# A change to a kernel

A Trainium2 kernel in raw Bass. Each change is traced through the code before it is run; then its result is given, and at the end why.

## The inputs

From the reference program:

~~~python
D_MODEL = 1024
BATCH = 1
SEQ = 256
DEPTH = 2
EPS = 1e-6
D_FF = 2816
CONV_WIDTH = 4
D_RG = D_MODEL // 2
RG_BLOCKS = 8
RG_C = 8.0
ML_HEADS = 4
D_ML = D_MODEL // 2
ML_HEAD_DIM = D_ML // ML_HEADS
ML_CHUNK = 128
D_AB_IN = 2 * D_RG + 4 * D_ML + 2 * ML_HEADS
NSA_HEADS = 16
NSA_GROUPS = 4
NSA_HEAD_DIM = 64
NSA_KV = NSA_GROUPS * NSA_HEAD_DIM
NSA_WIDTH = NSA_HEADS * NSA_HEAD_DIM
CMP_BLOCK = 32
CMP_STRIDE = 16
CMP_HIDDEN = 256
SEL_BLOCK = 64
SEL_TOPN = 8
WINDOW = 256
NSA_QBLOCK = 64
NSA_BRANCHES = 3
D_NSA_IN = NSA_WIDTH + 6 * NSA_KV + NSA_BRANCHES * NSA_HEADS
FORCED_SCORE = 1e6
N_EVEN = (DEPTH + 1) // 2
N_ODD = DEPTH // 2
PLE_DIM = 256
Q_BLOCK = 128
MLA_HEADS = 8
MLA_Q_LORA = 384
MLA_KV_LORA = 256
MLA_NOPE = 64
MLA_ROPE = 32
MLA_V = 64
MLA_QK = MLA_NOPE + MLA_ROPE
ROPE_THETA = 10000.0
GDN_HEADS = 4
GDN_DK = 128
GDN_DV = 128
GDN_CONV = 4
GDN_CHUNK = 64
GDN_KW = GDN_HEADS * GDN_DK
GDN_VW = GDN_HEADS * GDN_DV
GDN_CONV_CH = 2 * GDN_KW + GDN_VW
def setup_inputs(seed=0):
    out = dict(first_inputs(seed))
    for name, value in second_inputs(seed + 1).items():
        if name != "x":
            out[name + "_2"] = value
    return out
def setup_inputs(seed=0):
    import zlib
    import numpy as np
    out = dict(_drawn_inputs(seed))
    spreads = {}
    factors = {'rg_b_r': 8.0,
     'rg_b_i': 8.0,
     'ml_conv_b': 3.748,
     'ml_b_i': 200.0,
     'nsa_pe_k': 5.193,
     'nsa_k_b1': 8.0,
     'nsa_v_b1': 5.232,
     'nsa_b_gate': 2.873,
     'ln_ffn1_2': 3.174,
     'mla_q_a_norm_2': 8.0,
     'mla_kv_a_norm_2': 6.59,
     'mla_q_norm_2': 8.0,
     'mla_k_norm_2': 8.0,
     'gdn_out_norm_2': 10.957,
     'dsa_q_norm_2': 99.048,
     'dsa_k_norm_2': 31.201,
     'dsa_kidx_norm_2': 49.915,
     'ln_ffn2_2': 3.887,
     'ln_ple_2': 161.804}
    for name, (base, spread) in spreads.items():
        noise = np.random.default_rng([zlib.crc32(name.encode()), seed]).standard_normal(out[name].shape)
        drawn = base * np.exp(spread * noise) if base else spread * noise
        out[name] = jnp.asarray(drawn.astype(out[name].dtype))
    for name, factor in factors.items():
        out[name] = (out[name] * factor).astype(out[name].dtype)
    return out
~~~

## The kernel

This version passes the check below. Parts that the changes do not touch are left out, as marked.

~~~python
import numpy as np
import concourse.bass as bass
from concourse import mybir
from collections import namedtuple
from contextlib import ExitStack
F32 = mybir.dt.float32
I32 = mybir.dt.int32
R32 = mybir.dt.float32r
ALU = mybir.AluOpType
ACT = mybir.ActivationFunctionType
AX = mybir.AxisListType
MUL, ADD, SUB, MAX, MIN = ALU.mult, ALU.add, ALU.subtract, ALU.max, ALU.min
# ... lines 13 to 18 left out
EPS = 1e-6
# ... lines 20 to 28 left out
    both = lambda r: plain(f"nsa_kw1.{r}", 1024) + plain(f"nsa_vw1.{r}", 1024)
# ... lines 30 to 50 left out
    at, out = 0, {}
# ... lines 52 to 57 left out
        self.at, self.sem, self.names = {}, {}, []
# ... lines 59 to 66 left out
    def wait_ge(self, *names):
        for name in names if self.e is not None else ():
            sem, val = self.b.at[name]
            if self.met.get(sem, 0) < val:
                self.met[sem] = val
                self.e.wait_ge(self.b.sem[sem], val)
# ... lines 73 to 77 left out
    def done(self, inst, inc, sem=None, by=1):
# ... lines 79 to 88 left out
    def tt(self, out, a, b, op, inc=None, back=1):
        self.hold(back)
        self.done(self.e and self.e.tensor_tensor(out, a, b, op), inc)
    def ts(self, out, a, s1, s2, op0, op1, inc=None, back=1):
        self.hold(back)
        if s2 is None:
            self.done(self.e and self.e.tensor_scalar(out, a, s1, None, op0), inc)
        else:
            self.done(self.e and self.e.tensor_scalar(out, a, s1, s2, op0, op1), inc)
    def stt(self, out, a, s, b, op0, op1, inc=None, back=1):
        self.hold(back)
        self.done(self.e and self.e.scalar_tensor_tensor(out, a, s, b, op0, op1), inc)
    def cp(self, out, a, inc=None, back=1):
        self.hold(back)
        self.done(self.e and self.e.tensor_copy(out, a), inc)
    def rec(self, out, a, inc=None, back=1):
        self.hold(back)
        self.done(self.e and self.e.reciprocal(out, a), inc)
    def red(self, out, a, op, inc=None, back=1, negate=False):
        self.hold(back)
        self.done(self.e and self.e.tensor_reduce(out, a, AX.X, op, negate=negate), inc)
    def scan(self, out, a, b, init, op0, op1, inc=None, back=1):
        self.hold(back)
        self.done(self.e and self.e.tensor_tensor_scan(out, a, b, init, op0, op1), inc)
    def sumsq(self, junk, a, acc, inc=None, back=1):
        self.hold(back)
        self.done(self.e and self.e.tensor_tensor_reduce(out=junk, in0=a, in1=a, scale=1.0, scalar=0.0, op0=MUL, op1=ADD,
                                                         accum_out=acc), inc)
    def least(self, out, a, b, scale, acc, inc=None, back=1):
# ... lines 118 to 120 left out
    def set(self, out, v, inc=None, back=1):
        self.hold(back)
        self.done(self.e and self.e.memset(out, v), inc)
    def max8(self, out, a, inc=None, back=1):
        self.hold(back)
        self.done(self.e and self.e.max(out, a), inc)
    def strike(self, out, m, a, v, inc=None, back=1):
# ... lines 128 to 131 left out
    def rsqrt1(self, y, x, t, inc=None):
        self.tt(t, y, y, MUL)
        self.stt(t, t, 0.5, x, MUL, MUL)
        self.stt(y, t, 1.5, y, SUB, MUL, inc=inc)
    def rsqrt(self, y, x, t, inc=None):
        self.rsqrt0(y, x)
        for k in range(3):
            self.rsqrt1(y, x, t, inc=inc if k == 2 else None)
    def dma(self, dst, src, sem, inc=None):
        self.done(self.e and self.e.dma_start(dst, src), inc, sem, 16)
class Scal(Lane):
    def act(self, out, a, f, inc=None, back=1, **kw):
        self.hold(back)
        self.done(self.e and self.e.activation(out, a, f, **kw), inc)
    def dma(self, dst, src, sem, inc=None):
        self.done(self.e and self.e.dma_start(dst, src), inc, sem, 16)
class Mats(Lane):
    def mm(self, out, l, r, start, stop, inc=None):
# ... lines 150 to 152 left out
    def tr(self, out, a, ident, inc=None):
# ... lines 154 to 156 left out
    def mm3(self, out, lh, ll, rh, rl, start, stop, inc=None):
# ... lines 158 to 165 left out
        self.q, self.ends, self.before = list(range(len(self.aps))), [()] * len(self.aps), {}
# ... lines 167 to 169 left out
        self.before[use] = self.ends[k]
        return use
    def free(self, use):
        return self.before[use]
    def give(self, use, *ends):
        k = self.where[use]
        self.q.append(k)
        self.ends[k] = ends
# ... lines 178 to 180 left out
def build(nc, wts, vecs, rows4, rowb, cons, rgw, xin, out):
    ctx = ExitStack()
    with ctx:
        sb = lambda n, s, dt=F32: ctx.enter_context(nc.sbuf_tensor(n, s, dt))
        VO, NV = offsets(VEC)
        RO, NR = offsets(ROW)
        CO, NC = offsets(CON)
# ... lines 188 to 193 left out
        vt, rt, ct = sb("vt", [128, NV]), sb("rt", [128, NR]), sb("ct", [128, NC])
        r4, r0 = sb("r4", [4, 4]), sb("r0", [4, 128])
        small = sb("small", [128, 1024])
        work = sb("work", [128, NW])
        ps = Banks([ctx.enter_context(nc.psum_tensor(f"ps{i}", [128, 512], F32))[:, :] for i in range(8)])
        book = Book()
        def v3(ap, a):
            return ap.rearrange("p (a b) -> p a b", a=a)
        def fl(ap):
            return ap.rearrange("p a b -> p (a b)")
        def over(ap, n, m):
            return ap.unsqueeze(1).to_broadcast([ap.shape[0], n, m])
        def each(ap, n, m):
            return ap.unsqueeze(2).to_broadcast([ap.shape[0], n, m])
# ... lines 208 to 211 left out
        vec = lambda n, a=0, b=None: vt[:, VO[n][0] + a:VO[n][0] + (VO[n][1] if b is None else b)]
        row = lambda n: rt[:, RO[n][0]:RO[n][0] + RO[n][1]]
        con = lambda n: ct[:, CO[n][0]:CO[n][0] + CO[n][1]]
        hs = lambda h: slice(h * 128, h * 128 + 128)
# ... lines 216 to 241 left out
        def ahead(name, n=2):
            q = POS[name] + n
            return WHOLE[q] if q < len(WHOLE) else None
# ... lines 245 to 282 left out
        def hi(A, name, which=None):
# ... lines 284 to 291 left out
        def lo(E, name, which=None):
            for part in (parts(name) if which is None else which) if name else ():
                if part in parts(name) and f"{name}:lo{part}" not in E.mine and on_pool(name, part) == E.pool:
                    wh, wl, w = cut(name, part)
                    E.wait_ge(f"{name}:hi{part}")
                    E.tt(wl, w, wh.bitcast(F32), SUB, inc=f"{name}:lo{part}")
# ... lines 298 to 301 left out
        def cm_pe(P, piece, t, head=None, between=None):
# ... lines 303 to 318 left out
        def tms_pe(P, pieces, nk, n, t, between=None, head=None):
# ... lines 320 to 352 left out
        def in_dve(V, t, q, src, back=1):
            V.wait_ge(f"{t}.yh{q}")
            V.tt(XL[:, 2 * q:2 * q + 2, :], src[:, 2 * q:2 * q + 2, :], XH[:, 2 * q:2 * q + 2, :].bitcast(F32), SUB,
                 inc=f"{t}.yl{q}", back=back)
# ... lines 357 to 394 left out
        n_ss, n_x, n_r, n_h, n_t, n_q, n_s4, n_s5, n_f = sm(2), sm(2), sm(2), sm(2), sm(2), sm(2), sm(4), sm(4), sm(2)
# ... lines 396 to 466 left out
            def act(A):
                norm.act(A)
                for n in range(2):
                    for i in range(2):
                        A.wait_ge(f"{t}.gx{i}{n}")
                        A.act(SQ4[:, n, i, :], quarter(n, i), ACT.Square, accum_out=n_s5[:, 2 * n + i:2 * n + i + 1],
                              inc=f"{t}.sq2" if n and i else None)
# ... lines 474 to 499 left out
        def row_pe(P, t, use=None):
            bank = use or ps.take(f"{t}.rb")
            P.wait_ge(f"{t}.dg", *ps.free(bank))
            P.mm(ps[bank][:, 0:256], ONES, DG, True, True, inc=f"{t}.rb")
            if use is None:
                ps.give(bank, f"{t}.rbe")
        def row_dve(V, t, use=None):
            V.wait_ge(f"{t}.rb")
            V.cp(RB, ps[use or f"{t}.rb"][:, 0:256], inc=f"{t}.rbe")
        def softplus_dve(V, t, step, dst, x, t1, t2, t3, inc=None):
# ... lines 510 to 870 left out
        def ab_mixer(prev):
# ... lines 872 to 890 left out
            NC, COL = sm(8), sm(16)
# ... lines 892 to 1055 left out
            def silu_of(A, piece):
                D = place[piece[:-2]][1]
                d = D[:, 2 * int(piece[-1]):2 * int(piece[-1]) + 2, :]
                A.wait_ge(f"{piece}.cv")
                A.act(d, d, ACT.Silu, inc=f"{piece}.si")
# ... lines 1061 to 1160 left out
            def rows_dve(V, piece, dst):
                V.wait_ge(piece)
                V.tt(dst, v3(ps[piece], 2), over(RB, 2, 256), MUL, inc=f"{piece}.e")
# ... lines 1164 to 1180 left out
            def back_lo_dve(V, i):
                V.wait_ge(f"ab.yhb{i}")
                V.tt(XL[:, 4:8, hs(i)], YB[:, :, hs(i)], XH[:, 4:8, hs(i)].bitcast(F32), SUB, inc=f"ab.ylb{i}")
# ... lines 1184 to 1314 left out
        def nsa_mixer(prev):
# ... lines 1316 to 1320 left out
            QT = v3(buf(2048), 8)
# ... lines 1322 to 1629 left out
            def dve(V):
# ... lines 1631 to 1677 left out
                for i in range(2):
# ... lines 1679 to 1689 left out
                    V.wait_ge(f"nsa.ce{i}")
# ... lines 1691 to 1709 left out
        def even_mixer(prev):
# ... lines 1711 to 1720 left out
            OYf, VT = at(0, 2048), at(6144, 1024).rearrange("p (i h e) -> p i h e", i=2, h=8)
            OY = v3(OYf, 8)
            QT, KT = v3(at(2048, 2048), 8), v3(at(4096, 2048), 8)
# ... lines 1724 to 1740 stand in the diff
            s4, (x20, y20, t20) = sm(4), [sm(20) for _ in range(3)]
            pair = lambda ap: v3(ap, 2)
            GA, G, BE, g1, g2, g3 = [sm(8) for _ in range(6)]
            CE, EE = sm(16), sm(16)
            BR, KBC, KDC = [sm(8) for _ in range(3)]
            xx, RQK, t32, spe = sm(32), sm(32), sm(32), sm(2)
            KP, KP2, ka, kb = v3(sm(64), 2), v3(sm(64), 2), v3(sm(32), 2), v3(sm(32), 2)
            QS, GL = sm(8), [sm(8), sm(8)]
            RN = y20[:, 4:20]
            RK = RN[:, 8:16]
# ... lines 1751 to 1755 left out
            cos, sin = v3(con("cos"), 2), v3(con("sin"), 2)
# ... lines 1757 to 1763 left out
            def kv_pe(P):
# ... lines 1765 to 1767 left out
                for kts in (range(2), range(2, 8)):
                    for i in range(2):
                        P.wait_ge(*ps.free(f"ev.kv{i}"))
                        for kt in kts:
                            P.wait_ge(f"ev_kv:lo{kt // 3}", f"{t}.xl{kt // 2}", *(("ev_ab:lo",) if kt == 0 else ()))
# ... lines 1773 to 1778 left out
            def rows_pe(P):
                ps.take("ev.gc")
                P.wait_ge("ev.g", *ps.free("ev.gc"))
                P.mm(ps["ev.gc"][:, 0:8], bdT, G, True, True)
# ... lines 1783 to 1789 stand in the diff
                P.mm(ps["ev.bc"][:, 0:8], ONES[0:4, :], dnb[0:4, :], True, True, inc="ev.bc")
                ps.give("ev.bc", "ev.bce")
            def sums_pe(P, n):
                D = KSQ if n else QSQ
# ... lines 1794 to 1803 left out
            def sums_turn_pe(P):
                ps.take("ev.dn")
                P.wait_ge("ev.drc", *ps.free("ev.dn"))
                for i in range(2):
                    P.tr(ps["ev.dn"][:, i * 8:i * 8 + 8], SR[:, hs(i)], IDN[0:8, 0:8], inc="ev.dn" if i else None)
                ps.give("ev.dn", "ev.dne")
            def latents_pe(P):
# ... lines 1811 to 1817 stand in the diff
                    ps.give(use, f"ev.ct{j}")
# ... lines 1819 to 1833 left out
            def blocks_cast_pe(P, use, D, i, end, *needs):
                blocks_pe(P, use, end, lambda h, e, r, c: (con("mask4")[0:4, h * 128 + 64 * e:h * 128 + 64 * e + 64],
# ... lines 1836 to 1842 stand in the diff
                        *((f"ev_g{'kv'[n]}.{q}.si" for q in range(2))))
# ... lines 1844 to 1847 left out
            def beta_pe(P):
                ps.take("ev.bt")
                P.wait_ge("ev.br", "ev.gr", *ps.free("ev.bt"))
                P.tr(ps["ev.bt"][0:96, 256:384], GR2, IDN)
                for i in range(2):
                    P.tr(ps["ev.bt"][0:4, hs(i)], BR[:, i * 4:i * 4 + 4], IDN, inc="ev.bt" if i else None)
# ... lines 1854 to 1859 stand in the diff
                    for q in range(2):
                        use = f"ev.{name}{i}{q}.t"
                        ps.take(use)
                        P.wait_ge(f"ev.kr{i}" if name == "kt" else "ev.qr", *ps.free(use))
# ... lines 1864 to 1895 left out
            def side_pe(P, n):
                if n == 0:
# ... lines 1898 to 1903 stand in the diff
                    ps.take(piece)
# ... lines 1905 to 1913 left out
            def chunk_pe(P, n):
# ... lines 1915 to 1927 left out
                if n:
                    P.wait_ge(f"ev.qg{i}")
# ... lines 1930 to 1940 left out
            def back_pe(P, n, i):
                piece, use = f"{t}_w{n}.1", f"{t}.w{n}{i}"
                wh, wl = wide(piece)
                for j in range(4):
                    ws = slice(j * 512, j * 512 + 512)
                    P.wait_ge(f"{piece}:lo{j // 2}", f"ev.ylb{i}")
                    P.mm3(ps[use], XH[:, 4 + j, hs(i)], XL[:, 4 + j, hs(i)], wh[:, ws], wl[:, ws], False, j == 3,
                          inc=(piece if i else f"{piece}:i0") if j == 3 else f"{piece}:a" if i and j == 1 else None)
# ... lines 1949 to 1970 stand in the diff
                        ps.take(use)
                        P.wait_ge("ev_kvup:ld", "ev.ct4", *ps.free(use))
                        for kt in range(2):
# ... lines 1974 to 1998 stand in the diff
                    solved_pe(P, i)
# ... lines 2000 to 2019 left out
            def taps_act(A, piece):
                D, n = place[piece[:-2]]
                q = int(piece[-1])
                A.wait_ge(f"{piece}.e")
                for u in range(2):
                    c = 2 * q + u
                    A.act(D[:, c, :], XP[:, c, 4:260], ACT.Copy, scale=cw(n)(3, c), inc=f"{piece}.di" if u else None, back=1 + u)
            def silu_of(A, piece):
                D, _ = place[piece[:-2]]
                d = D[:, 2 * int(piece[-1]):2 * int(piece[-1]) + 2, :]
                A.wait_ge(f"{piece}.cv")
                A.act(d, d, ACT.Silu, inc=f"{piece}.si")
# ... lines 2032 to 2035 left out
            def side_act(A, n):
                if n <= 10 and n % 2:
# ... lines 2038 to 2049 stand in the diff
                          inc=f"ev.ve{i}" if h == 3 else None, back=8)
            def heads_act(A, name, DT):
                for i in range(2):
# ... lines 2053 to 2059 stand in the diff
                A.wait_ge(f"ev.bo{i}")
                for h in range(4):
                    A.act(VB[i][:, hs(h)], ps[f"ev.bo{i}"][:, hs(h)], ACT.Square, scale=QS[:, i * 4 + h:i * 4 + h + 1],
                          accum_out=sq[:, i * 4 + h:i * 4 + h + 1], inc=f"ev.bos{i}" if h == 3 else None, back=4 if h else 1)
# ... lines 2064 to 2072 left out
            def act(A):
                A.wait_ge("ev_ab:ld", gone(ahead("ev_kv", -2), 2))
# ... lines 2075 to 2079 left out
                for i in range(2):
                    A.wait_ge("ev_kv" if i else "ev_kv:i0")
# ... lines 2082 to 2088 left out
                hi(A, ahead("ev_gk.0"))
# ... lines 2090 to 2153 stand in the diff
                        A.wait_ge(f"ev.kw{i}{e}")
# ... lines 2155 to 2158 left out
                in_act(A, t, 0, OY, "ev.ot3", "ev_z.1")
# ... lines 2160 to 2169 stand in the diff
                q = int(piece[-1])
                V.wait_ge(piece)
                V.tt(XP[:, 2 * q:2 * q + 2, 4:260], v3(ps[piece], 2), over(RB, 2, 256), MUL, inc=f"{piece}.e")
            def taps_dve(V, piece):
                D, n = place[piece[:-2]]
                q = int(piece[-1])
                V.wait_ge(f"{piece}.di")
# ... lines 2177 to 2181 left out
            def level_dve(V, lv):
                for i in range(2):
# ... lines 2184 to 2187 left out
                    V.tt(U[i], U[i], ps[f"ev.xu{lv}{i}"][:, 0:256], SUB, inc=f"ev.ut{lv + 1}{i}", back=2 if lv < 5 else 1)
# ... lines 2189 to 2195 stand in the diff
                elif n <= 10 and n % 2 == 0:
# ... lines 2197 to 2202 stand in the diff
                V.ts(x8[:, o], sq[:, o], 1.0 / 128, EPS, MUL, ADD)
# ... lines 2204 to 2206 left out
            def gate_dve(V, q):
                V.wait_ge(f"ev_z.{q}")
                V.tt(v3(ZZ[:, q * 512:q * 512 + 512], 2), v3(ps[f"ev_z.{q}"], 2), over(RB, 2, 256), MUL, inc=f"ev_z.{q}.e")
# ... lines 2210 to 2215 stand in the diff
                i, e = n // 2, n % 2
                r = slice(64 * e, 64 * e + 64)
                if n:
                    V.wait_ge(f"ev.ws{n}")
# ... lines 2220 to 2225 stand in the diff
                elif n < 3:
# ... lines 2227 to 2230 left out
            def dve(V):
                gq, gk = row("mla_q_norm_2"), row("mla_k_norm_2")
                for q in range(1, 5):
                    norm.dve(V, q)
                    if q == 1:
# ... lines 2236 to 2258 stand in the diff
                V.set(GR2[:, 64:96], 1.0, inc="ev.gr")
                rows_dve(V, "ev_gk.0")
                lo(V, ahead("ev_gk.0"))
# ... lines 2262 to 2354 stand in the diff
                    V.cp(T[i], ps[f"ev.uv{i}"], inc=f"ev.uu{i}")
                chunk_dve(V, 0)
# ... lines 2357 to 2376 stand in the diff
                        V.wait_ge(f"{t}_w{n}.1" + ("" if i else ":i0"))
                        V.tt(xv, ps[f"{t}.w{n}{i}"], xv, ADD, inc=f"{t}.x{i}{n}")
                        if i == 1 and n == 0:
                            lo(V, ahead(f"{t}_w0.1"), (0, 1))
# ... lines 2381 to 2387 stand in the diff
                for lv in range(6):
                    for i in range(2):
                        G_.wait_ge(f"ev.b{i}.e")
                        if lv:
                            G_.wait_ge(f"ev.am{lv - 1}{i}")
                        if lv == 1:
                            G_.wait_ge(f"ev.ut1{i}")
                        G_.tt(v3(AM[i], 4), v3(ATm[i], 4), over(LEV[:, lv, :], 4, 64), MUL, inc=f"ev.lv{lv}{i}")
            return Stage(pe, act, dve, pool)
        def odd_mixer(prev):
# ... lines 2398 to 2403 left out
            KT, VV, QT, SQ, DK = v3(buf(512), 2), v3(buf(512), 2), v3(buf(2048), 8), buf(2560), buf(512)
            OT = v3(buf(2048), 8)
            SM, PT, st = v3(buf(4 * 384), 4), v3(buf(2 * 384), 2), sm(32)
            WR, WI, m8, r2 = v3(sm(64), 8), v3(sm(16), 2), [sm(8), sm(8)], sm(2)
            x2, y2, t2, table = sm(2), sm(2), sm(2), sm(1)
            x20, RN, t20 = sm(20), sm(20), sm(20)
# ... lines 2410 to 2427 left out
            def index_sums_pe(P):
                ps.take("od.k2")
                P.wait_ge("od.kx2", *ps.free("od.k2"))
# ... lines 2431 to 2456 left out
            def sums_pe(P, use, tiles, first=True):
# ... lines 2458 to 2476 left out
            def key_scale_pe(P):
                ps.take("od.kr")
                P.wait_ge("od.dk", *ps.free("od.kr"))
                P.mm(ps["od.kr"], ONES, DK, True, True, inc="od.kr")
                ps.give("od.kr", "od.kn")
            def added_pe(P, n, i):
                wi, use = v3(raw("pl_i_1"), 2), f"pl1.pi{n}{i}"
                ps.take(use)
                P.wait_ge("pl_p_1:ld", "pl_i_1:ld", *ps.free(use))
# ... lines 2486 to 2539 left out
            def act(A):
                A.wait_ge("od_kx:ld")
# ... lines 2542 to 2842 left out
def _layout(inp):
    D = 1024
# ... lines 2845 to 2892 left out
    o["ev_gq"], o["ev_gk"], o["ev_gv"] = [tiles(w[:, 672:1184])], [tiles(w[:, 1184:1696])], [tiles(w[:, 1696:2208])]
# ... lines 2894 to 2903 left out
    at = 0
# ... lines 2905 to 2969 left out
~~~

## The check

Each version is built for the chip and then run in the instruction-level simulator with its race detector on. The run must end, and the outputs must be finite and agree with the reference within bounds. A version can fail by a data race, a semaphore race, a deadlock, NaN or inf, wrong values, a read of memory that it has not written, or a refusal by the build. The simulator fills memory that was never written with NaN and refuses most reads of bytes that still belong to an earlier tile.

## Change 1, to the kernel above

~~~diff
--- before.py
+++ after.py
@@ -1724,17 +1724,18 @@
             Q3, K3, V3 = v3(at(7168, 1024), 4), v3(at(14336, 1024), 4), v3(at(15360, 1024), 4)
             KBG, VB, KD, XX, T = [two_(a) for a in (8192, 9216, 10240, 13312, 15360)]
             ATm, QKM, XB4, U, TB4, AM = [[at(a + 512 * i, 256) if a != 11264 else at(a + 256 * i, 256) for i in range(2)]
-                                         for a in (11264, 12288, 13312, 14336, 15360, 16384)]
+                                         for a in (11264, 12288, 13312, 12544, 13568, 16384)]
             LEV, BD, ID = v3(at(11776, 384), 6), at(12160, 64), at(12224, 64)
             WT, S_ = two_(2048), at(3072, 512)
             SZ, ZZ = v3(at(4096, 1024), 4), at(5120, 1024)
-            XP, T4 = v3(at(16384, 1040), 4), v3(at(12288, 1024), 4)
+            XP = v3(at(16384, 1040), 4)
             KSQ, QSQ = at(8192, 1024), at(9216, 1024)
             SM, PT = v3(at(17408, 1152), 3), v3(at(18560, 768), 2)
             QR, KR = at(17792, 1536).rearrange("p (i h d) -> p i h d", i=2, h=8), at(0, 1536).rearrange("p (i h d) -> p i h d", i=2, h=8)
-            R = [at(1536, 256)[0:4, :], at(1792, 256)[0:4, :], at(17424, 256)[0:4, :]]
+            R = [at(1536, 256)[0:4, :], at(1792, 256)[0:4, :], at(16640, 256)[0:4, :]]
             CQ, CT, CK = v3(at(2048, 768), 2), v3(at(2816, 1280), 5), v3(at(5632, 512), 2)
-            junk, SQ2, SR = at(2816, 384), at(4096, 1536), at(10240, 256)[0:8, :]
+            junk, SR = at(2816, 384), at(10240, 256)[0:8, :]
+            SQK, SQQ, SQT = at(4096, 512), [at(8192, 768), at(8960, 768)], at(9728, 512)
             KA = v3(at(19328, 80), 2)
             TQ, GR2 = [v3(sm(32), 2) for _ in range(4)], sm(96)
             GC, BC = sm(1), sm(8)
@@ -1783,7 +1784,7 @@
                 P.mm(ps["ev.gc"][:, 8:16], con("blk"), G, True, True)
                 for i in range(2):
                     P.mm(ps["ev.gc"][0:4, 128 + i * 128:256 + i * 128], G[:, i * 4:i * 4 + 4], bdT, True, True, inc="ev.gc" if i else None)
-                ps.give("ev.gc", "ev.r2", "ev.ce")
+                ps.give("ev.gc", "ev.r0", "ev.ce")
             def consts_pe(P):
                 ps.take("ev.bc")
                 P.wait_ge(*ps.free("ev.bc"))
@@ -1811,7 +1812,7 @@
                 for j in (3, 4, 0, 1, 2):
                     use = f"ev.lt{j}"
                     ps.take(use)
-                    P.wait_ge("ev.cn", *ps.free(use))
+                    P.wait_ge(*(f"ev{'_q.e' if j < 3 else '.kve'}{i}" for i in range(2)), *ps.free(use))
                     D, o = (CQ, j * 128) if j < 3 else (CK, (j - 3) * 128)
                     for i in range(2):
                         P.tr(ps[use][:, hs(i)], D[:, i, o:o + 128], IDN, inc=use if i else None)
@@ -1836,7 +1837,7 @@
                                                            D[:, i * 128 + 64 * e:i * 128 + 64 * e + 64]), *needs)
             def decay_pe(P):
                 for i in range(2):
-                    blocks_cast_pe(P, f"ev.g{i}", R[0], i, f"ev.gx{i}", "ev.r2")
+                    blocks_cast_pe(P, f"ev.g{i}", R[0], i, f"ev.gx{i}", "ev.r0")
             def turn4_pe(P, n, i):
                 D = (K3, V3)[n]
                 four_pe(P, f"ev.t{'kv'[n]}{i}", f"ev.{'kv'[n]}e{i}", lambda o, h, inc: P.tr(o, D[:, h, hs(i)], IDN, inc),
@@ -1854,6 +1855,7 @@
                 ps.give("ev.bt", "ev.r1")
             def strength_pe(P, i):
                 blocks_cast_pe(P, f"ev.b{i}", R[1], i, f"ev.b{i}.e", "ev.r1")
+            def reach_pe(P, i):
                 cast_pe(P, f"ev.e{i}", R[2][:, hs(i)], f"ev.qg{i}", "ev.r2")
             def heads_pe(P, name, D):
                 for i in range(2):
@@ -1898,6 +1900,10 @@
                     level_pe(P, 0, 0)
                 elif n <= 10:
                     level_pe(P, (n + 1) // 2, (n + 1) % 2)
+                if n in (5, 9):
+                    reach_pe(P, n // 9)
+                if n >= 7:
+                    turn4_pe(P, (n - 7) % 2, (n - 7) // 2)
             def gate_pe(P, q, u):
                 piece = f"ev_z.{q}"
                 if not u:
@@ -1949,22 +1955,23 @@
                 ps.give(use, f"{t}.x{i}{n}")
             def results_pe(P, i):
                 four_pe(P, f"ev.oy{i}", f"ev.oye{i}", lambda o, h, inc: P.tr(o, KBG[i][:, hs(h)], IDN, inc), f"ev.on{i}")
+            def second_pe(P):
+                sums_pe(P, 0)
+                decay_pe(P)
+                sums_turn_pe(P)
             def pe(P):
                 kv_pe(P)
-                row_pe(P, t)
-                cm_pe(P, "ev_gk.0", t)
+                cm_pe(P, "ev_gk.0", t, between=lambda P: row_pe(P, t))
                 consts_pe(P)
                 cm_pe(P, "ev_gk.1", t)
                 cm_pe(P, "ev_gq.0", t)
                 cm_pe(P, "ev_gq.1", t)
-                rows_pe(P)
                 tms_pe(P, ("ev_q",), 8, 384, t)
                 cm_pe(P, "ev_gv.0", t)
                 sums_pe(P, 1)
-                sums_pe(P, 0)
-                decay_pe(P)
-                sums_turn_pe(P)
-                cm_pe(P, "ev_gv.1", t, between=latents_pe)
+                latents_pe(P)
+                rows_pe(P)
+                cm_pe(P, "ev_gv.1", t, between=second_pe)
                 for i in range(2):
                     for hf in range(2):
                         use = f"ev.ku{i}{hf}"
@@ -1974,25 +1981,22 @@
                             P.mm(ps[use], CT[:, 3 + kt, hs(i)], wkv[:, kt, hf * 512:hf * 512 + 512], kt == 0, kt == 1,
                                  inc=("ev_kvup" if i and hf else use) if kt else None)
                         ps.give(use, f"{use}.e")
+                beta_pe(P)
                 for i in range(2):
                     inner_pe(P, i)
                 for i in range(2):
                     for hf in range(2):
                         use = f"ev.qu{i}{hf}"
                         ps.take(use)
-                        P.wait_ge("ev_qup:ld", *ps.free(use))
+                        P.wait_ge("ev_qup:ld", "ev.ct2", *ps.free(use))
                         for kt in range(3):
                             P.mm(ps[use][:, 0:384], CT[:, kt, hs(i)], wq[:, kt, hf * 384:hf * 384 + 384], kt == 0, kt == 2,
                                  inc=("ev_qup" if i and hf else use) if kt == 2 else None)
                         ps.give(use, f"{use}.e")
                 for i in range(2):
-                    turn4_pe(P, 0, i)
-                    turn4_pe(P, 1, i)
-                beta_pe(P)
-                for i in range(2):
                     strength_pe(P, i)
+                heads_pe(P, "kt", KR)
                 heads_pe(P, "qt", QR)
-                heads_pe(P, "kt", KR)
                 att_pe(P, t, jobs, 3, SM, PT, side_pe)
                 gate_pe(P, 0, 0)
                 for i in range(2):
@@ -2038,12 +2042,15 @@
                     level_act(A, (n + 1) // 2)
                 if n in (1, 3, 5, 7):
                     hi(A, f"ev_z.{n // 4}", (n // 2 % 2,))
-            def scaled4_act(A, i):
+                if n >= 7:
+                    (values4_act if n % 2 == 0 else keys4_act)(A, (n - 7) // 2)
+            def keys4_act(A, i):
                 A.wait_ge(f"ev.tk{i}", "ev.kbc")
                 for h in range(4):
                     A.act(KBG[i][:, hs(h)], ps[f"ev.tk{i}"][:, hs(h)], ACT.Copy, scale=KBC[:, i * 4 + h:i * 4 + h + 1], back=8 if h else 1)
                     A.act(KD[i][:, hs(h)], ps[f"ev.tk{i}"][:, hs(h)], ACT.Copy, scale=KDC[:, i * 4 + h:i * 4 + h + 1],
                           inc=f"ev.ke{i}" if h == 3 else None, back=8)
+            def values4_act(A, i):
                 A.wait_ge(f"ev.tv{i}")
                 for h in range(4):
                     A.act(VB[i][:, hs(h)], ps[f"ev.tv{i}"][:, hs(h)], ACT.Copy, scale=BE[:, i * 4 + h:i * 4 + h + 1],
@@ -2053,7 +2060,7 @@
                     for q in range(2):
                         use = f"ev.{name}{i}{q}.t"
                         kw = dict(scale=GC[0:96, :]) if name == "kt" else {}
-                        A.wait_ge(use, "ev.qr")
+                        A.wait_ge(use)
                         A.act(DT[0:96, 4 * q:4 * q + 4, hs(i)], v3(ps[use][0:96, :], 4), ACT.Copy,
                               inc=f"ev.{name}{i}{q}" if i + q < 2 else f"ev.{name}1", **kw)
             def result_act(A, i):
@@ -2090,64 +2097,69 @@
                 taps_act(A, "ev_gk.0")
                 softplus_act(A, t, 2, g1, g2, g3)
                 hi(A, ahead("ev_gk.1"))
+                hi(A, ahead("ev_gq.0"))
                 taps_act(A, "ev_gk.1")
                 silu_of(A, "ev_gk.0")
+                hi(A, ahead("ev_gq.1"))
                 for i in range(2):
                     A.act(junk[:, 0:256], CK[:, i, :], ACT.Square, accum_out=s4[:, 2 + i:3 + i])
                     A.act(junk[:, 0:32], KA[:, i, 0:32], ACT.Square, accum_out=spe[:, i:i + 1], inc="ev.spe" if i else None)
-                hi(A, ahead("ev_gq.0"))
                 taps_act(A, "ev_gq.0")
                 silu_of(A, "ev_gk.1")
-                hi(A, ahead("ev_gq.1"))
-                taps_act(A, "ev_gq.1")
-                silu_of(A, "ev_gq.0")
                 A.wait_ge("ev_gk.0.si", "ev_gk.1.si")
                 A.act(KSQ, fl(K3), ACT.Square, inc="ev.sq1")
-                hi(A, ahead("ev_q"))
+                hi(A, ahead("ev_q"), (0,))
+                taps_act(A, "ev_gq.1")
+                for i in range(2):
+                    A.wait_ge("ev_q" if i else "ev_q:i0")
+                    A.act(CQ[:, i, :], ps[f"ev_q/{i}"][:, 0:384], ACT.Copy, scale=n_r[:, i:i + 1], inc=f"ev_q.e{i}")
+                    A.act(junk, CQ[:, i, :], ACT.Square, accum_out=s4[:, i:i + 1], inc="ev.lat" if i else None)
+                silu_of(A, "ev_gq.0")
+                hi(A, ahead("ev_q"), (1,))
                 silu_of(A, "ev_gq.1")
                 A.wait_ge("ev_gq.0.si", "ev_gq.1.si")
                 A.act(QSQ, fl(Q3), ACT.Square, inc="ev.sq0")
                 A.wait_ge("ev.ce")
-                A.act(R[0], ps["ev.gc"][0:4, 128:384], ACT.Copy)
-                A.act(R[2], ps["ev.gc"][0:4, 128:384], ACT.Exp, inc="ev.r2")
-                A.act(EE, CE, ACT.Exp, inc="ev.ee")
+                A.act(R[0], ps["ev.gc"][0:4, 128:384], ACT.Copy, inc="ev.r0")
+                taps_act(A, "ev_gv.0")
+                for j in (3, 4, 0, 1, 2):
+                    g = vec("mla_q_a_norm_2")[:, j:j + 1] if j < 3 else vec("mla_kv_a_norm_2")[:, j - 3:j - 2]
+                    A.wait_ge(f"ev.lt{j}")
+                    A.act(CT[:, j, :], ps[f"ev.lt{j}"][:, 0:256], ACT.Copy, scale=g, inc=f"ev.ct{j}")
                 for i in range(2):
                     A.wait_ge(f"ev.g{i}")
                     for h in range(4):
                         c = slice(64 * h, 64 * h + 64)
                         A.act(XB4[i][:, c], ps[f"ev.g{i}"][:, c], ACT.Relu, scale=-1.0, bias=CE[:, i * 4 + h:i * 4 + h + 1],
                               inc=f"ev.gx{i}" if h == 3 else None, back=4 if h else 1)
-                    A.act(XB4[i], XB4[i], ACT.Exp, scale=-1.0, inc=f"ev.xe{i}")
-                taps_act(A, "ev_gv.0")
-                for j in (3, 4, 0, 1, 2):
-                    g = vec("mla_q_a_norm_2")[:, j:j + 1] if j < 3 else vec("mla_kv_a_norm_2")[:, j - 3:j - 2]
-                    A.wait_ge(f"ev.lt{j}")
-                    A.act(CT[:, j, :], ps[f"ev.lt{j}"][:, 0:256], ACT.Copy, scale=g, inc=f"ev.ct{j}")
                 silu_of(A, "ev_gv.0")
                 taps_act(A, "ev_gv.1")
+                A.wait_ge("ev.y20")
                 for i in range(2):
                     for hf in range(2):
                         b3 = v3(ps[f"ev.ku{i}{hf}"], 4)
                         A.wait_ge("ev_kvup" if i and hf else f"ev.ku{i}{hf}")
-                        A.act(KR[:, i, 4 * hf:4 * hf + 4, 0:64], b3[:, :, 0:64], ACT.Copy, back=2)
-                        A.act(VT[:, i, 4 * hf:4 * hf + 4, :], b3[:, :, 64:128], ACT.Copy, inc=f"ev.ku{i}{hf}.e", back=2)
+                        A.act(KR[:, i, 4 * hf:4 * hf + 4, 0:64], b3[:, :, 0:64], ACT.Copy, scale=y20[:, 2 + i:3 + i], back=2)
+                        A.act(VT[:, i, 4 * hf:4 * hf + 4, :], b3[:, :, 64:128], ACT.Copy, scale=y20[:, 2 + i:3 + i], inc=f"ev.ku{i}{hf}.e", back=2)
                     if i:
-                        silu_of(A, "ev_gv.1")
                         A.wait_ge("ev.rd10")
-                    A.act(v3(SQ2[:, 0:512], 8), KR[:, i, :, 0:64], ACT.Square, inc=f"ev.s21{i}")
-                for i in range(2):
-                    for hf in range(2):
-                        A.wait_ge("ev_qup" if i and hf else f"ev.qu{i}{hf}")
-                        A.act(QR[:, i, 4 * hf:4 * hf + 4, :], v3(ps[f"ev.qu{i}{hf}"][:, 0:384], 4), ACT.Copy, inc=f"ev.qu{i}{hf}.e", back=2)
-                    A.wait_ge("ev.rd00" if i else "ev.rd11")
-                    A.act(v3(SQ2[:, 512:1280], 8), QR[:, i, :, :], ACT.Square, inc=f"ev.s20{i}")
+                    A.act(v3(SQK, 8), KR[:, i, :, 0:64], ACT.Square, inc=f"ev.s21{i}")
                 A.wait_ge("ev.bt")
                 A.act(GC[0:96, :], ps["ev.bt"][0:96, 256:257], ACT.Copy)
                 A.act(R[1], ps["ev.bt"][0:4, 0:256], ACT.Copy, inc="ev.r1")
-                for i in range(2):
-                    scaled4_act(A, i)
+                silu_of(A, "ev_gv.1")
+                for i in range(2):
+                    A.act(XB4[i], XB4[i], ACT.Exp, scale=-1.0, inc=f"ev.xe{i}")
+                A.act(EE, CE, ACT.Exp, inc="ev.ee")
+                A.act(R[2], R[0], ACT.Exp, inc="ev.r2")
+                for i in range(2):
+                    for hf in range(2):
+                        A.wait_ge("ev_qup" if i and hf else f"ev.qu{i}{hf}")
+                        A.act(QR[:, i, 4 * hf:4 * hf + 4, :], v3(ps[f"ev.qu{i}{hf}"][:, 0:384], 4), ACT.Copy, scale=y20[:, i:i + 1],
+                              inc=f"ev.qu{i}{hf}.e", back=2)
+                    A.act(v3(SQQ[i], 8), QR[:, i, :, :], ACT.Square, inc=f"ev.s20{i}")
+                heads_act(A, "kt", KT)
                 heads_act(A, "qt", QT)
-                heads_act(A, "kt", KT)
                 att_act(A, t, jobs, 3, SM, PT, st, side_act)
                 for i in range(2):
                     for e in range(2):
@@ -2160,10 +2172,12 @@
                 in_act(A, t, 1, OY, "ev.ot3", back=2)
                 hi(A, ahead("ev_z.1"))
                 gate_act(A, 1)
+                hi(A, ahead("ev_w0.0"), (0,))
                 result_act(A, 1)
+                hi(A, ahead("ev_w1.0"), (0,))
                 back_act(A, 0)
-                hi(A, ahead("ev_w0.0"))
-                hi(A, ahead("ev_w1.0"))
+                hi(A, ahead("ev_w0.0"), (1,))
+                hi(A, ahead("ev_w1.0"), (1,))
                 back_act(A, 1)
                 last_act(A, t)
             def rows_dve(V, piece):
@@ -2189,7 +2203,7 @@
             def side_dve(V, n):
                 if n == 0:
                     for i in range(2):
-                        V.wait_ge(f"ev.lv0{i}", "ev.tv1")
+                        V.wait_ge(f"ev.lv0{i}")
                         V.tt(v3(U[i], 4), over(ID, 4, 64), v3(AM[i], 4), SUB, inc=f"ev.ut1{i}")
                         V.wait_ge(f"ev.am0{i}")
                         V.tt(v3(TB4[i], 4), over(ID, 4, 64), v3(ps[f"ev.am0{i}"][:, 0:256], 4), SUB, inc=f"ev.tt1{i}", back=2)
@@ -2197,6 +2211,13 @@
                     level_dve(V, n // 2)
                 if n in (2, 4, 6, 8):
                     lo(V, f"ev_z.{(n - 1) // 4}", ((n - 1) // 2 % 2,))
+                if n in (6, 10):
+                    reach_dve(V, n // 10)
+            def reach_dve(V, i):
+                q3, b = Q3[:, :, hs(i)], v3(ps[f"ev.e{i}"], 4)
+                V.wait_ge(f"ev.e{i}")
+                V.cp(v3(GL[i], 2), b[:, :, 63:128:64].rearrange("p h e -> p e h"))
+                V.tt(q3, q3, b, MUL, inc=f"ev.qg{i}")
             def result_dve(V, i):
                 o = slice(4 * i, 4 * i + 4)
                 V.wait_ge(f"ev.bos{i}")
@@ -2210,6 +2231,7 @@
             def back_dve(V, i):
                 V.wait_ge("ev.zt1", f"ev.oy{i}")
                 V.stt(OY[:, 4:8, hs(i)], v3(ps[f"ev.oy{i}"], 4), vec("gdn_out_norm_2"), SZ[:, :, hs(i)], MUL, MUL, inc=f"ev.oye{i}")
+            def back_lo_dve(V, i):
                 V.wait_ge(f"ev.yhb{i}")
                 V.tt(XL[:, 4:8, hs(i)], OY[:, 4:8, hs(i)], XH[:, 4:8, hs(i)].bitcast(F32), SUB, inc=f"ev.ylb{i}")
             def chunk_dve(V, n):
@@ -2220,6 +2242,9 @@
                     V.tt(XX[i][r, :], T[i][r, :], ps[f"ev.ws{n}"][r, :], SUB, inc=f"ev.vn{n}")
                 else:
                     V.cp(XX[i][r, :], T[i][r, :], inc="ev.vn0")
+                if n == 2:
+                    in_dve(V, t, 0, OY)
+                    in_dve(V, t, 1, OY, back=2)
                 if n == 0:
                     V.wait_ge("ev.ks0")
                     V.cp(S_, ps["ev.ks0"], inc="ev.st0")
@@ -2236,23 +2261,11 @@
                         lo(V, "ev_kv", (2,))
                     if q == 3:
                         lo(V, "ev_gk.0", (0,))
+                V.set(XP[:, :, 0:4], 0.0, inc="ev.z")
+                lo(V, ahead("ev_kv"), (1,))
                 row_dve(V, t)
-                V.set(XP[:, :, 0:4], 0.0)
-                a1, a2 = over(gq[:, 64:80], 2, 16), over(gq[:, 80:96], 2, 16)
-                for k, (tab, g) in enumerate(((cos, a1), (sin, a2), (cos, a2), (sin, a1))):
-                    V.tt(TQ[k], tab, g, MUL, back=2)
-                lo(V, ahead("ev_kv"), (1,))
-                V.wait_ge("ev.ka0", "ev.ka1")
-                V.tt(KP, KA[:, :, 0:32], over(gk[:, 64:96], 2, 32), MUL)
-                k1, k2 = KP[:, :, 0:16], KP[:, :, 16:32]
-                V.tt(ka, k2, sin, MUL)
-                V.tt(kb, k1, sin, MUL, back=2)
-                V.tt(KP2[:, :, 0:16], k1, cos, MUL, back=3)
-                V.tt(KP2[:, :, 16:32], k2, cos, MUL, back=4)
-                V.tt(KP2[:, :, 0:16], KP2[:, :, 0:16], ka, SUB, back=2)
-                V.tt(KP2[:, :, 16:32], KP2[:, :, 16:32], kb, ADD, back=2)
                 lo(V, ahead("ev_kv"))
-                V.wait_ge("ev.bce")
+                V.wait_ge("ev.bce", "ev.ka0", "ev.ka1")
                 V.tt(pair(GA), KA[:, :, 32:36], over(BC[:, 0:4], 2, 4), ADD)
                 softplus_dve(V, t, 0, G, GA, g1, g2, g3)
                 V.tt(GR2[:, 0:64], gq[:, 0:64], gk[:, 0:64], MUL)
@@ -2262,93 +2275,88 @@
                 softplus_dve(V, t, 1, G, GA, g1, g2, g3)
                 taps_dve(V, "ev_gk.0")
                 lo(V, ahead("ev_gk.1"))
+                rows_dve(V, "ev_gk.1")
+                V.wait_ge("ev.be")
+                V.ts(BE, BE, 1.0, 0.5, ADD, MUL)
+                lo(V, ahead("ev_gq.0"))
+                taps_dve(V, "ev_gk.1")
+                V.wait_ge("ev_gk.0.di")
+                rows_dve(V, "ev_gq.0")
+                lo(V, ahead("ev_gq.1"))
+                taps_dve(V, "ev_gq.0")
+                V.wait_ge("ev_gk.1.di")
+                rows_dve(V, "ev_gq.1")
+                lo(V, ahead("ev_q"), (0,))
                 softplus_dve(V, t, 2, G, GA, g1, g2, g3)
                 V.tt(pair(G), pair(G), over(BC[:, 4:8], 2, 4), MUL, inc="ev.g")
-                V.wait_ge("ev.be")
-                V.ts(BE, BE, 1.0, 0.5, ADD, MUL)
-                rows_dve(V, "ev_gk.1")
-                taps_dve(V, "ev_gk.1")
-                lo(V, ahead("ev_gq.0"))
-                V.wait_ge("ev_gk.0.di")
-                rows_dve(V, "ev_gq.0")
-                taps_dve(V, "ev_gq.0")
-                lo(V, ahead("ev_gq.1"))
-                V.wait_ge("ev_gk.1.di")
-                rows_dve(V, "ev_gq.1")
+                taps_dve(V, "ev_gq.1")
+                lo(V, ahead("ev_q"), (1,))
+                V.wait_ge("ev_gq.0.di")
+                rows_dve(V, "ev_gv.0")
                 V.wait_ge("ev.gc")
                 V.cp(CE[:, 0:8], ps["ev.gc"][:, 0:8])
                 V.stt(CE[:, 8:16], ps["ev.gc"][:, 8:16], 64.0, CE[:, 0:8], MUL, SUB, inc="ev.ce")
-                taps_dve(V, "ev_gq.1")
-                lo(V, ahead("ev_q"))
-                V.wait_ge("ev.spe")
-                for i in range(2):
-                    V.wait_ge("ev_q" if i else "ev_q:i0")
-                    V.ts(CQ[:, i, :], ps[f"ev_q/{i}"][:, 0:384], n_r[:, i:i + 1], None, MUL, None, inc=f"ev_q.e{i}")
-                    V.sumsq(junk, CQ[:, i, :], s4[:, i:i + 1])
+                taps_dve(V, "ev_gv.0")
                 V.wait_ge("ev.dr")
                 V.cp(SR, ps["ev.dr"][0:8, 0:256], inc="ev.drc")
+                V.wait_ge("ev.lat", "ev.spe")
                 V.ts(x20[:, 0:2], s4[:, 0:2], 1.0 / 384, EPS, MUL, ADD)
                 V.ts(x20[:, 2:4], s4[:, 2:4], 1.0 / 256, EPS, MUL, ADD, back=2)
                 V.wait_ge("ev.dn")
                 V.ts(x20[:, 4:20].rearrange("p (n i h) -> p n i h", n=2, i=2),
                      ps["ev.dn"][:, 0:16].rearrange("p (i n h) -> p n i h", i=2, n=2), 1.0, EPS, MUL, ADD, inc="ev.dne", back=3)
-                V.rsqrt(y20, x20, t20)
-                for i in range(2):
-                    V.ts(CK[:, i, :], CK[:, i, :], y20[:, 2 + i:3 + i], None, MUL, None, back=1 + i)
-                    V.ts(CQ[:, i, :], CQ[:, i, :], y20[:, i:i + 1], None, MUL, None, inc="ev.cn" if i else None, back=2)
-                V.wait_ge("ev_gq.0.di")
-                rows_dve(V, "ev_gv.0")
-                taps_dve(V, "ev_gv.0")
+                V.rsqrt(y20, x20, t20, inc="ev.y20")
+                V.tt(BR, BE, RK, MUL, inc="ev.br")
                 V.wait_ge("ev_gq.1.di")
                 rows_dve(V, "ev_gv.1")
                 V.ts(QS, RN[:, 0:8], 128.0 ** -0.5, None, MUL, None)
-                V.tt(BR, BE, RK, MUL, inc="ev.br")
-                V.wait_ge("ev.ee")
-                V.tt(KDC, EE[:, 8:16], RK, MUL)
-                V.tt(KBC, BR, EE[:, 0:8], MUL, inc="ev.kbc")
+                taps_dve(V, "ev_gv.1")
+                for i in range(2):
+                    V.wait_ge(f"ev.s21{i}")
+                    o = slice(16 + i * 8, 24 + i * 8)
+                    V.red(xx[:, o], v3(SQK, 8), ADD, inc=f"ev.rd1{i}")
+                    V.ts(xx[:, o], xx[:, o], spe[:, i:i + 1], None, ADD, None)
+                kk = slice(16, 32)
+                V.ts(xx[:, kk], xx[:, kk], 1.0 / 96, EPS, MUL, ADD)
+                V.rsqrt(RQK[:, kk], xx[:, kk], t32[:, kk])
                 for i in range(2):
                     V.wait_ge(f"ev.xe{i}", "ev.blocks")
                     for h in range(4):
                         c = slice(64 * h, 64 * h + 64)
                         V.stt(XB4[i][:, c], XB4[i][:, c], RK[:, i * 4 + h:i * 4 + h + 1], BD, MUL, MUL, back=4 if h else 1)
-                taps_dve(V, "ev_gv.1")
-                for i in range(2):
-                    V.wait_ge(f"ev.s21{i}")
-                    o = slice(16 + i * 8, 24 + i * 8)
-                    V.red(xx[:, o], v3(SQ2[:, 0:512], 8), ADD, inc=f"ev.rd1{i}")
-                    V.ts(xx[:, o], xx[:, o], spe[:, i:i + 1], None, ADD, None)
                 for i in range(2):
                     V.wait_ge(f"ev.k2{i}")
                     V.tt(ATm[i], XB4[i], ps[f"ev.k2{i}"][:, 0:256], MUL, inc=f"ev.at{i}")
                     V.wait_ge(f"ev.qk{i}")
                     V.tt(QKM[i], XB4[i], ps[f"ev.qk{i}"][:, 0:256], MUL, inc=f"ev.qkm{i}")
-                for i in range(2):
-                    V.wait_ge(f"ev.s20{i}")
-                    V.red(xx[:, i * 8:i * 8 + 8], v3(SQ2[:, 512:1280], 8), ADD, inc=f"ev.rd0{i}")
+                V.wait_ge("ev.kp")
+                for i in range(2):
+                    rk = RQK[:, 16 + i * 8:24 + i * 8]
+                    V.tt(KR[:, i, :, 64:96], over(KP2[:, i, :], 8, 32), each(rk, 8, 32), MUL, back=1 + i)
+                    V.tt(KR[:, i, :, 0:64], KR[:, i, :, 0:64], each(rk, 8, 64), MUL, inc=f"ev.kr{i}", back=2)
+                V.wait_ge("ev.ee")
+                V.tt(KDC, EE[:, 8:16], RK, MUL)
+                V.tt(KBC, BR, EE[:, 0:8], MUL, inc="ev.kbc")
+                for i in range(2):
+                    V.wait_ge(f"ev.b{i}")
+                    V.tt(ATm[i], ATm[i], ps[f"ev.b{i}"][:, 0:256], MUL, inc=f"ev.b{i}.e")
+                V.wait_ge("ev.s200", "ev.s201")
                 q1, q2 = QR[:, :, :, 64:80], QR[:, :, :, 80:96]
                 four = lambda ap: ap.rearrange("p (i h d) -> p i h d", i=2, h=8)
                 by8 = lambda ap: ap.unsqueeze(2).to_broadcast([128, 2, 8, 16])
-                ra, rb_ = four(SQ2[:, 0:256]), four(SQ2[:, 256:512])
+                ra, rb_ = four(SQT[:, 0:256]), four(SQT[:, 256:512])
                 V.tt(ra, q2, by8(TQ[1]), MUL, back=2)
                 V.tt(rb_, q1, by8(TQ[3]), MUL, back=2)
                 V.tt(q1, q1, by8(TQ[0]), MUL, back=2)
                 V.tt(q2, q2, by8(TQ[2]), MUL, back=2)
                 V.tt(q1, q1, ra, SUB, back=2)
                 V.tt(q2, q2, rb_, ADD, inc="ev.qr", back=2)
-                V.ts(xx, xx, 1.0 / 96, EPS, MUL, ADD)
-                V.rsqrt(RQK, xx, t32)
-                for i in range(2):
-                    rk = RQK[:, 16 + i * 8:24 + i * 8]
-                    V.tt(KR[:, i, :, 64:96], over(KP2[:, i, :], 8, 32), each(rk, 8, 32), MUL, back=1 + i)
-                    V.tt(KR[:, i, :, 0:64], KR[:, i, :, 0:64], each(rk, 8, 64), MUL, inc=f"ev.kr{i}", back=2)
-                V.ts(RQK[:, 0:16], RQK[:, 0:16], -(96.0 ** -0.5), None, MUL, None, inc="ev.rq")
-                for i in range(2):
-                    V.wait_ge(f"ev.b{i}")
-                    V.tt(ATm[i], ATm[i], ps[f"ev.b{i}"][:, 0:256], MUL, inc=f"ev.b{i}.e")
-                    q3, b = Q3[:, :, hs(i)], v3(ps[f"ev.e{i}"], 4)
-                    V.wait_ge(f"ev.e{i}")
-                    V.cp(v3(GL[i], 2), b[:, :, 63:128:64].rearrange("p h e -> p e h"))
-                    V.tt(q3, q3, b, MUL, inc=f"ev.qg{i}")
+                qq = slice(0, 16)
+                for i in range(2):
+                    V.red(xx[:, i * 8:i * 8 + 8], v3(SQQ[i], 8), ADD, back=1 + i)
+                V.ts(xx[:, qq], xx[:, qq], 1.0 / 96, EPS, MUL, ADD)
+                V.rsqrt(RQK[:, qq], xx[:, qq], t32[:, qq])
+                V.ts(RQK[:, qq], RQK[:, qq], -(96.0 ** -0.5), None, MUL, None, inc="ev.rq")
                 att_dve(V, t, jobs, 3, SM, st, side_dve)
                 for i in range(2):
                     V.wait_ge(f"ev.uv{i}")
@@ -2357,20 +2365,21 @@
                 gate_dve(V, 0)
                 lo(V, ahead("ev_z.0"))
                 chunk_dve(V, 1)
-                in_dve(V, t, 0, OY)
-                in_dve(V, t, 1, OY, back=2)
                 chunk_dve(V, 2)
                 lo(V, ahead("ev_z.1"), (0,))
                 gate_dve(V, 1)
                 lo(V, ahead("ev_z.1"), (1,))
                 chunk_dve(V, 3)
                 result_dve(V, 0)
+                lo(V, ahead("ev_w0.0"), (0,))
                 result_dve(V, 1)
                 back_dve(V, 0)
-                lo(V, ahead("ev_w0.0"))
                 lo(V, ahead("ev_w1.0"), (0,))
+                back_lo_dve(V, 0)
+                lo(V, ahead("ev_w0.0"), (1,))
                 back_dve(V, 1)
                 lo(V, ahead("ev_w1.0"), (1,))
+                back_lo_dve(V, 1)
                 for i in range(2):
                     for n in range(2):
                         xv = X[:, i, n * 512:n * 512 + 512]
@@ -2381,7 +2390,20 @@
                             if t in follow:
                                 follow[t].dve(V, 0)
             def pool(G_):
+                gq, gk = row("mla_q_norm_2"), row("mla_k_norm_2")
+                a1, a2 = over(gq[:, 64:80], 2, 16), over(gq[:, 80:96], 2, 16)
                 G_.wait_ge(f"{t}.dg")
+                for k, (tab, g) in enumerate(((cos, a1), (sin, a2), (cos, a2), (sin, a1))):
+                    G_.tt(TQ[k], tab, g, MUL, back=2)
+                G_.wait_ge("ev.ka0", "ev.ka1")
+                G_.tt(KP, KA[:, :, 0:32], over(gk[:, 64:96], 2, 32), MUL)
+                k1, k2 = KP[:, :, 0:16], KP[:, :, 16:32]
+                G_.tt(ka, k2, sin, MUL)
+                G_.tt(kb, k1, sin, MUL, back=2)
+                G_.tt(KP2[:, :, 0:16], k1, cos, MUL, back=3)
+                G_.tt(KP2[:, :, 16:32], k2, cos, MUL, back=4)
+                G_.tt(KP2[:, :, 0:16], KP2[:, :, 0:16], ka, SUB, back=2)
+                G_.tt(KP2[:, :, 16:32], KP2[:, :, 16:32], kb, ADD, inc="ev.kp", back=2)
                 G_.tt(LEV, v3(con("lev"), 6)[:, :, 0:64], v3(con("lev"), 6)[:, :, 64:128], ADD)
                 G_.tt(BD, bdT[:, 0:64], bdT[:, 64:128], ADD, back=2)
                 G_.tt(ID, IDN[:, 0:64], IDN[:, 64:128], ADD, inc="ev.blocks", back=3)
~~~

### Trace

1. The hunks, in order.
- Layout: `U` to 12544, `TB4` to 13568, `R[2]` to 16640. `T4` and `SQ2` go. `SQK`, `SQQ`, `SQT` come at 4096, 8192/8960 and 9728.
- `ev.gc` is given back on `ev.r0`; `decay_pe` waits on it.
- Latent transposes wait on `ev_q.e`/`ev.kve` instead of `ev.cn`.
- `reach_pe` splits from `strength_pe`; reach and `turn4_pe` move into the attention side work.
- PE order: `row_pe` inside gk.0, `rows_pe` later, `second_pe` inside gv.1, `beta_pe` earlier, kt heads before qt.
- ACT: CQ scaling and sums, `y20` as evacuation scale, delayed Exps, keys/values split, w0/w1 `hi` by halves.
- DVE: the order follows; rope constants go to Pool with `ev.kp`; `in_dve` goes into chunk 2; `back_lo_dve` splits off.

2. Layout of the solve buffers. QKM takes 12288-12544 and 12800-13056; U takes 12544-12800 and 13056-13312, so they interleave. XB4 takes 13312-13568 and 13824-14080; TB4 takes 13568-13824 and 14080-14336. XX spans 13312-14336. Does XX overwrite a live TB4? XX is first written in `chunk_dve(V, 0)`, after both `V.cp(T[i], ps[f"ev.uv{i}"]...)`; those matmuls follow the levels on PE, whose matmuls complete in order by the Trainium skill's TensorE page. TB4 is dead by then. K3 (14336) and V3 (15360) are now left alone during the solve, so dropping `"ev.tv1"` from `side_dve` takes no needed order with it.

3. `R[2]` at 16640-16896 lies between AM[0] (16384-16640) and AM[1] (16896-17152), inside XP (16384-17424). Are XP's taps finished? ACT writes R[2] after `silu_of(A, "ev_gv.1")`, which waits `ev_gv.1.cv`, after DVE's gv.0 and gv.1 taps. SM begins at 17408. Its source R[0] is at 1536-1792; KR ends at 1536. Both hold.

4. Square buffers. SQK 4096-4608 starts where CT (2816-4096) ends. Its second fill waits `ev.rd10`. KT covers it later, but ACT's kt copies wait for PE transposes that wait `ev.kr{i}`, after both reductions. So losing the `"ev.qr"` wait does not expose SQK, and the rope temporaries moved to SQT. SQQ and SQT cover KSQ/QSQ, whose last PE reader is `sums_pe(P, 0)`, ahead of qu; ACT waits the qu matmuls first. DVE waits `ev.s200`/`ev.s201` before SQT. KBG/VB land there only at side step 7 or later, behind DVE attention work that follows the reductions.

5. Arithmetic. CQ and CK now go unscaled through the up-projections. The output partitions are tokens, so `scale=y20[:, 2 + i:3 + i]` for KR and VT and `y20[:, i:i + 1]` for QR apply the same row factor. Squares are taken after it. `A.wait_ge("ev.y20")` meets the inc on the last step of `rsqrt`. `ev.lat` and `ev.spe` cover s4 and spe. The split rsqrt uses disjoint halves of xx, RQK and t32. Values agree.

6. Is there a cycle around gc, CT and y20? PE runs latents, `rows_pe`, then gv.1 with sums 0, decay, turn. `rows_pe` needs `ev.g`; DVE reaches it with gq.1, the `lo` of `ahead("ev_q")` half 0 and ACT's softplus behind it. ACT waits `ev.ce`, writes R[0], does gv.0 taps, CT, then waits `ev.g{i}`. With dr held, seven banks rotate through five lt, gc and gv.1, so g0, g1 and dn plausibly follow lt3, lt4 and lt0: ends ct3, ct4, ct0, all ahead of ACT's wait on g. `ev.drc` follows gv.0 taps on DVE, which need nothing later. Then dn, y20, `rows_dve` gv.1, and ACT's gv.1 taps in turn. No cycle in the printed order; the exact `take` places inside `sums_pe` and `cm_pe` are left out.

7. The next stretch. ku needs ct4 and banks that ACT or DVE have freed. ACT's i=1 Square waits `ev.rd10`, which DVE posts after gv.1 taps. `beta_pe` precedes inner, so ACT's `ev.bt` is met before `ev.xe`; DVE's at/qkm then follow. qu waits ct2. DVE does kr, ee, then b{i}; PE's strength comes before kt and qt heads. `ev.qr` comes after `ev.b{i}.e`, but PE issues strength before the qt heads, so the qt wait cannot hold back strength. This resolves.

8. Pool operands. TQ, KP, ka, kb and KP2 are SBUF fp32 `tt`, legal there. KP2's subtract with `back=2` has KP2's first half two back, and the add has the second half two back; KP is closed by `ka`'s default back. DVE waits `ev.kp` before KP2 and, later on its queue, TQ. Pool waits `ev.ka0`/`ev.ka1` for KA. Row constants are read after `{t}.dg`; their load wait is left out.

9. Side indices. For n = 7, 8, 9, 10 PE turns (K,0), (V,0), (K,1), (V,1); ACT runs keys 0, values 0, keys 1, values 1. `n // 9` at 5 and 9 gives 0 and 1; DVE's `n // 10` at 6 and 10 gives 0 and 1. An n of 11 would index a third tile. The level schedule ends exactly at n = 10, with levels 0-5, which fits eight jobs plus depth three, but `jobs` is left out. Q3's in-place scaling waits `ev.e{i}`, after inner's reads on PE. GL and qg precede the chunks.

10. Gate and tail. `in_dve` in chunk 2 comes after vn2 rather than before. Its yh waits were met formerly without vn2, so for vn2 the move only relaxes. ACT's earlier `hi(A, ahead("ev_w0.0"), (0,))` needs w0.0 consumed by PE; those matmuls use attention results, not `result_act(1)`. Their exact place is left out. DVE's `lo` of w0.0 half 0 matches that `hi`; w1.0 half 0 matches before `back_act(A, 0)`; halves 1 follow it. Each `ylb` comes after its `yhb`.

11. PSUM neighbours. ACT's R[0] read and DVE's CE reads share gc, but ACT waits `ev.ce`. The e banks are read by DVE alone, tk/tv by ACT alone. Old names: T4 and SQ2 have no printed use left; taps' unseen body accumulates in D.

12. Forecast: no printed line gives a fault. The riskiest new access is R[2] inside XP, closed by `A.wait_ge(f"{piece}.cv")` in `silu_of`. What remains is a bank wait or a job need in left-out lines. A pass is forecast.

Verdict before the run: it passes the check (chance of passing: 77 in 100).

### Result

The version passed the check. It also gave the right result on a Trainium2 chip.

## Why change 1 passed

A near version failed with a data race:

~~~text
PsumBankConflict: PSUM bank conflict (core 0): DVE READ(ps4) and the earlier Activation READ(ps4) both use PSUM bank 4, partitions 0-31, and nothing orders them: the earlier instruction is Activation instruction #1167 and engine DVE is only synchronized with Activation instructions through #1164.
Prior Instruction I-16956 : ACT Activation wait:S[scalar_done]>=1163 out=[dt.float32@work_set+1536:[[20000, 4], [1, 256]]] in=[dt.float32@ps4_set+128:[[512, 4], [1, 256]], 0, 1, 0] func=ActivationFunctionType.Copy  update:S[scalar_done]++1
[cut]
~~~

From that version to this one:

~~~diff
--- before.py
+++ after.py
@@ -2120,5 +2120,5 @@
                 A.wait_ge("ev_gq.0.si", "ev_gq.1.si")
                 A.act(QSQ, fl(Q3), ACT.Square, inc="ev.sq0")
-                A.wait_ge("ev.gc")
+                A.wait_ge("ev.ce")
                 A.act(R[0], ps["ev.gc"][0:4, 128:384], ACT.Copy, inc="ev.r0")
                 taps_act(A, "ev_gv.0")
@@ -2128,5 +2128,5 @@
                     A.act(CT[:, j, :], ps[f"ev.lt{j}"][:, 0:256], ACT.Copy, scale=g, inc=f"ev.ct{j}")
                 for i in range(2):
-                    A.wait_ge(f"ev.g{i}", "ev.ce")
+                    A.wait_ge(f"ev.g{i}")
                     for h in range(4):
                         c = slice(64 * h, 64 * h + 64)
~~~

The tight place is the bank of `ev.gc`. DVE reads it twice, for `CE[:, 0:8]` and `CE[:, 8:16]`, and ACT reads `ps["ev.gc"][0:4, 128:384]` into `R[0]`. The columns are disjoint, but partitions 0-3 of one bank are shared. The PSUM skill page counts two engines' reads of one bank and quadrant at once as a collision.

In this version ACT runs `A.wait_ge("ev.ce")` before the copy, and DVE posts `ev.ce` on its last gc read. So both DVE reads are complete before ACT reads the bank. The same wait covers ACT's later use of `CE` as a Relu bias, which is why the loop can wait on `ev.g{i}` alone.

The near version waited only on `ev.gc`, the matmuls' signal, and put `ev.ce` at the Relu. Its message names a DVE READ and an ACT Copy of four partitions and 256 columns from offset 128 of ps4, which is the `R[0]` copy, with bank 4, partitions 0-31, and nothing ordering them. The DVE instruction is not printed by text; it is likely the first `CE` copy.

The trace in hindsight. Step 11 decided it: "ACT's R[0] read and DVE's CE reads share gc, but ACT waits `ev.ce`", the exact pair the near version left open. Steps 6, 8, 9 and 10 rested partly on left-out lines: the take places in `sums_pe` and `cm_pe`, the row constants' load, `jobs`, and the place where w0.0 is consumed. Step 6 also argued the bank rotation only as plausible. The pass settles those doubts for this build in the simulator; the stated chip result agrees. The closing step named `R[2]` inside XP as the riskiest access. That one is closed, while the near run shows the gc bank was the place that broke.

To carry over. When reads of one PSUM bank and quadrant by ACT and DVE are reordered, check that one engine is ordered after the other's last read there, since a wait on the producing matmul alone leaves the two reads unordered even at disjoint columns.
